# A change to a kernel

A Trainium2 kernel in raw Bass. Each change is traced through the code before it is run; then its result is given, and at the end why.

## The inputs

From the reference program:

~~~python
D_MODEL = 1024
BATCH = 1
SEQ = 512
DEPTH = 1
EPS = 1e-6
NEG = -1e30
A_HEADS = 8
A_KV_HEADS = 2
A_HEAD_DIM = 64
WINDOW = 128
BLOCK = 128
N_BUCKETS = 32
MAX_DISTANCE = 128
B_HEADS = 8
Q_LORA = 384
KV_LORA = 256
NOPE_DIM = 64
ROPE_DIM = 32
V_DIM = 64
ROPE_THETA = 10000.0
A_WIDTH = A_HEADS * A_HEAD_DIM
B_WIDTH = B_HEADS * V_DIM
MIX_WIDTH = A_WIDTH + B_WIDTH
IN_SPLITS = (A_WIDTH, A_KV_HEADS * A_HEAD_DIM, A_KV_HEADS * A_HEAD_DIM, Q_LORA, KV_LORA, ROPE_DIM)
IN_WIDTH = sum(IN_SPLITS)
N_EXPERTS = 16
EXPERT_FF = 1024
CAPACITY_FACTOR = 2
GRID_W = 64
CTX_LEN = 256
N_MIXERS = 2
A_HEADS_2 = 4
A_DK = 128
A_DV = 256
N_DIR = 2
CHUNK = 64
D_FF = 2816
A_PROJ = 2 * A_HEADS_2 * A_DK + A_HEADS_2 * A_DV + D_MODEL + 2 * N_DIR * A_HEADS_2
N_A = sum(1 for i in range(DEPTH) if i % N_MIXERS == 0)
N_B = DEPTH - N_A
_drawn_inputs = setup_inputs
def setup_inputs(seed=0):
    out = dict(first_inputs(seed))
    for name, value in second_inputs(seed + 1).items():
        if name != "x":
            out[name + "_2"] = value
    return out
def setup_inputs(seed=0):
    import zlib
    import numpy as np
    out = dict(_drawn_inputs(seed))
    spreads = {}
    factors = {'a_sink': 8.0,
     'b_mod_2': 3.183,
     'g_mix_2': 3.853,
     'g_ffn_2': 5.35,
     'a_head_gain_2': 8.0,
     'f_b_conv_2': 8.0}
    for name, (base, spread) in spreads.items():
        noise = np.random.default_rng([zlib.crc32(name.encode()), seed]).standard_normal(out[name].shape)
        drawn = base * np.exp(spread * noise) if base else spread * noise
        out[name] = __import__('jax').numpy.asarray(drawn.astype(out[name].dtype))
    for name, factor in factors.items():
        out[name] = (out[name] * factor).astype(out[name].dtype)
    return out
~~~

## The kernel

This version passes the check below. Parts that the changes do not touch are left out, as marked.

~~~python
from contextlib import ExitStack
import math
import numpy as np
import concourse.bass as bass
from concourse import mybir
F32 = mybir.dt.float32
F32R = mybir.dt.float32r
ALU = mybir.AluOpType
ACT = mybir.ActivationFunctionType
AX = mybir.AxisListType
P = 128
S = 512
D = 1024
NT = S // P
KD = D // P
HALF = 512
# ... lines 17 to 33 left out
SLOT = 2048
RINGN = 16
# ... lines 36 to 45 left out
SHARED = {
# ... lines 47 to 49 left out
    "pe_route": "pe_wo pe_h2T pe_lp pe_lg pe_affT pe_posT",
# ... lines 51 to 74 left out
    "act_ctx": "ssqc rscs xc hcT vc",
# ... lines 76 to 81 left out
class Marks:
# ... lines 83 to 90 left out
    def inc(self, name, key=0, by=1):
        shared = SEM_OF.get(name, name)
        self.count[shared] = self.count.get(shared, 0) + by
        self.here[name, key] = self.count[shared]
        return self.sem(name), by
    def at(self, name, key=0):
        return self.sem(name), self.value(name, key)
    def value(self, name, key):
        assert not self.known or (name, key) in self.known, (name, key)
# ... lines 100 to 123 left out
def program(nc, I, out, known):
# ... lines 125 to 129 left out
    with ctx:
        M = Marks(nc, ctx, known)
        inc, at = M.inc, M.at
        base = -(-nc.sbuf_base // 32) * 32
        SB = ctx.enter_context(nc.sbuf_tensor("sb", [P, WORDS], F32))
# ... lines 135 to 144 left out
        def sb(off, *shape):
            n = int(np.prod(shape))
            v = SB[:, off:off + n]
            if len(shape) == 2:
                return v.rearrange("p (a b) -> p a b", a=shape[0])
            if len(shape) == 3:
                return v.rearrange("p (a b c) -> p a b c", a=shape[0], b=shape[1])
            return v
        def view(v, *shape):
            return v.rearrange("p (a b) -> p a b", a=shape[0])
        def bank(b, n=HALF):
            return PS[:, b * HALF:b * HALF + n]
# ... lines 157 to 196 left out
        assert where[0] <= T16, where[0] - T16
        hot, outside, bvec = modrow[:, 0, :], modrow[:, 1, :], modrow[:, 2, :]
        w_in, w_in_lo, w_in_hi = (view(v[:, 0:KD * 1440], KD) for v in (RAW, R_LOW, R_MID))
        w_qb = sb(W_QB, 3, 768)
        w_kvb = sb(W_KVB, 2, 1024)
        w_o = view(place("raw_o", W_O, KD * D, F32)[:, :], KD)
        w_mod = [sb(o, 3072) for o in (0, 3072, 6144, W_O, W_O + 3072)]
        x_res = sb(XR, NT, D)
        xT_hi = [place(f"r_xhi{k}", T16 + k * S, S, F32R) for k in range(KD)]
        xT_lo = [place(f"r_xlo{k}", QKV + k * S, S, F32R) for k in range(KD)]
        junk = sb(QKV + 7168, D)
        zsq = sb(XR, NT, QKW)
        zqk = sb(Z, NT, QKW)
        zr = sb(Z + NT * QKW, NT, ZR)
        cqT = sb(Z, 5, S)
        qTa = sb(QKV, 4, S)
        kz = sb(QKV + 2048, 2, S)
        bias = sb(QKV + 4096, AH, 384)
        pA = sb(XR, 8, 384)
        ptA = sb(T16 + 2048, 4, 384)
        oT = view(place("x_ot", T16, KD * S, F32)[:, :], KD)
        wo_hi, wo_lo = view(R_LOW[:, 0:KD * D], KD), view(R_MID[:, 4096:4096 + KD * D], KD)
        oT_hi = [R_LOW[:, 8192 + k * S:8192 + (k + 1) * S] for k in range(4)] \
            + [place(f"r_oh{k}", o, S, F32R)[:, :] for k, o in enumerate((Z + 4096, Z + 4608, Z + 5120, SPARE))]
        oT_lo = [R_TOP[:, k * S:(k + 1) * S] for k in range(KD)]
        qb = sb(QKV, NT, 768)
        kb = sb(QKV + 3072, NT, 768)
        vb = sb(QKV + 6144, NT, 512)
        pB = [sb(o, S) for o in (SPARE, SPARE + S, SPARE + 2 * S, Z + 4096)]
        pT = [[sb(XR + 2048 * g + 1024 * e, NT, 256) for e in range(2)] for g in range(2)]
        sqB = [sb(XR + 2560, 1280), sb(XR + 1024, 1280)]
        rope_t = sb(XR, 4 * 128)
        qkT_hi, qkT_lo = ([[place(f"r_{part}{j}{h}", o + 1024 * n + 512 * j, S, F32R)[0:BW, :] for j in range(2)]
                           for h, o in enumerate((Z, Z + 2048, RING + 6 * SLOT, RING + 7 * SLOT))] for n, part in enumerate(("bh", "bl")))
        sqA = sb(9216, 2, 4, P)
        sumO = sb(10240, 2, S)
        sqG = sb(11264, 2, 256)
        rO = mxA[:, 0:8]
        h2 = sb(Z, NT, D)
        h2T = sb(QKV + 4096, 2, KD, P)
        g2row = sb(QKV + 6144, D)
        junk2 = sb(SPARE + 512, D)
        lpart = [sb(SPARE + 1536 + P * i, P) for i in range(2)]
        lsel = max8.rearrange("p a b -> p (a b)")
        wr_g = csil
        rows16 = sb(Z + 4096, 2, S)
        scan16, work = rows16[0:16, 0, :], rows16[0:16, 1, :]
        sel = sb(SPARE, S)[0:16, :]
# ... lines 245 to 250 stand in the diff
        h2lo = [place(f"r_h2lo{t}", Z + t * D, D, F32R) for t in range(NT)]
        xeT = sb(Z + 4096, 2, KD, CAP)
        YEHI, YE = QKV + 4096, QKV + 5120
        yehi = place("r_yehi", YEHI, D, F32R)
        yelo = place("r_yelo", YE, D, F32R)
        ye = sb(YE, D)
        xe = place("x_rows", YEHI, D, F32)
        actT = [sb(Z + 4096, 4, P), sb(Z + 5120, 4, P)]
        GT = place("r_gt", SPARE, S, F32R)
        sil = act = sb(SPARE + 512, S)
        onehot = view(place("r_onehot", SPARE + 1024, NT * P, F32R)[:, :], NT)
        MDX = MDV + 1
        vm = sb(12288, 6 * MH, MDX).rearrange("p (t h) c -> p t h c", h=MH)
        kTm = sb(18456, MH, S)
        qTm = sb(20504, MH, S)
        kr = sb(MODROW, MH, NT, MDK)
        krc = sb(SPARE, NCT, MH * MDK)
# ... lines 268 to 274 stand in the diff
        Mn_lo = place("r_mnl", QKV + 6656, S, F32R)[0:36, :]
        ident_r = place("r_id", QKV + 7680, 40, F32R)[0:36, :]
        refs = sb(QKV + 7936, 7, 36)[0:36, :, :]
        gates = sb(Z, 5, ALLN)
        osig = sb(Z, NT, D)
        xs = sb(T16, NT, D)
        ym = sb(T16, NT, D)
        decay = [sb(QKV + 4096, 2, S), sb(QKV, 2, S)]
        qs = [sb(QKV + 5120, 2, S), sb(QKV + 1024, 2, S)]
        kp = [sb(o, 2 * 5, MDK).rearrange("p (d t) c -> p d t c", d=2) for o in (Z + 4096, QKV + 2048)]
        def state_at(h, d, i):
            n = 4 * d + i
            if n == 7:
                return sb(SPARE + 1024 + MDX * (h % 2), MDX)
            return sb((22552, 8192)[h % 2] + MDX * n, MDX)
        ccol, floor = (v.rearrange("p (n d h) -> p n d h", n=NT, d=2) for v in (negA, sumA))
        smalls = st2.rearrange("p a t h -> p (a t h)")
        acol = smalls[:, 0:48].rearrange("p (t d h) -> p t d h", t=6, d=2)
        refcol = smalls[:, 48:80].rearrange("p (i d h) -> p i d h", i=4, d=2)
        gcolm = st.rearrange("p t c -> p (t c)")[:, 0:24].rearrange("p (i d h) -> p i d h", i=3, d=2)
        rM = mxA
        rsv = rs.rearrange("p (n h) -> p n h", h=MH)
        bmrow = sb(QKV + 7168, 2, HALF)
        GATE_AT = [(m // 4, m % 4, n) for n, m in enumerate((4, 5, 10, 11))]
        ga_b = sb(QKV, 2, D)
        gfin = sb(QKV + 2048, D)
        conv = view(CONV[:, :], 3, S)
        def b_unit(u):
            g, j = divmod(u, 4)
            return 2 * (g // 2) + j // 2, 2 * (g % 2) + j % 2
        def a_width(b):
            return (2 if b // 2 in (0, NT - 1) else 3) * P
        PROJ = [("k", 0), ("k", 1), ("q", 0), ("q", 1)] + [("v", j) for j in range(4)] + [("o", j) for j in range(4)]
        def p_raw(n):
            return RAW[:, n % 3 * 2048:(n % 3 + 1) * 2048]
        def p_lo(n):
            return R_LOW[:, n % 3 * 2048:(n % 3 + 1) * 2048]
        def p_hi(n):
            return R_LOW[:, 6144 + n % 3 * 2048:6144 + (n % 3 + 1) * 2048]
        def proj_end(n):
            kind, j = PROJ[n]
            if kind in "vo":
                return ("pe_" + kind, (j // 2, 5 if kind == "v" else 3)) if j % 2 else ("pe_" + kind + "h", j // 2)
            return {"k": ("pe_kc", (j, 1)), "q": ("pe_ql", 2 * j + 1)}[kind]
        hT_hi = [R_H[:, k * S:(k + 1) * S] for k in range(KD)]
        hT_lo, hT_x = ([place(f"r_h{n}{k}", T16 + k * S, S, dt)[:, :] for k in range(KD)] for n, dt in (("l", F32R), ("x", F32)))
        hcT_hi = [R_H[:, 4096 + k * CTXN:4096 + (k + 1) * CTXN] for k in range(KD)]
# ... lines 322 to 361 left out
        bank_of = {}
        EXPERT_ORDER = [("g", 0), ("u", 0), ("g", 1), ("u", 1), ("y", 0), ("y", 1)]
        @block.tensor
        def _(pe):
# ... lines 366 to 403 left out
            for half in range(2):
# ... lines 405 to 407 left out
                for k in range(KD):
# ... lines 409 to 421 left out
                    for i in range(6):
                        t, c, kk = (i // 3, i % 3, k) if half == 0 else (2 + k // 4, (6 * (k % 4) + i) // 8, (6 * k + i) % 8)
                        if kk == 0:
                            nb(("z", t, c), ("z_a" if c == 1 else "z_d", (t, c)))
                        tok, col = slice(t * P, (t + 1) * P), slice(c * ZCH, (c + 1) * ZCH)
                        mm = split_product(bank(bank_of["z", t, c], ZCH), xT_hi[kk][:, tok], xT_lo[kk][:, tok],
                                           w_in_hi[:, kk, col], w_in_lo[:, kk, col], kk == 0, kk == KD - 1)
                        if kk == KD - 1:
# ... lines 430 to 470 left out
            for b in range(8):
# ... lines 472 to 478 left out
                for i in range(4):
                    x = nb(("At", b, i), ("ptA_" + "da"[i % 2], (b, i)), banks=5)
                    pe.wait_ge(*at("Ap", (b, i)))
                    for kk in range(nk):
                        tr = pe.transpose(bank(x)[:, kk * P:(kk + 1) * P], pA[:, 4 * (b % 2) + i, kk * P:(kk + 1) * P], ident)
                    tr.then_inc(*inc("pe_At", (b, i)))
                x = nb(("Ao", b), ("oTa", b), banks=5)
                for i0 in (0, 2):
                    for i in (i0, i0 + 1):
                        pe.wait_ge(*at("ptA_" + "da"[i % 2], (b, i)))
                    for kk in range(nk):
                        for i in (i0, i0 + 1):
                            o = PS[64 * (i % 2):64 * (i % 2) + 64, x * HALF + (i // 2) * P:x * HALF + (i // 2 + 1) * P]
                            mm = pe.matmul(o, zr[:, lo + kk, g * AD:(g + 1) * AD], ptA[:, i, kk * P:(kk + 1) * P],
                                           start=(kk == 0), stop=(kk == nk - 1), skip_group_check=True)
# ... lines 494 to 552 left out
            def b_values(g):
                x = fixed(7, ("Bo", g), ("oTb", g))
                for kk in range(NT):
                    for e in range(2):
                        if kk == 0:
                            pe.wait_ge(*at("ptB", 4 * g + 2 * e + 1))
                        h = 2 * (g // 2) + e
                        mm = pe.matmul(PS[64 * e:64 * e + 64, x * HALF:x * HALF + 256], vb[:, kk, h * VD:(h + 1) * VD],
                                       pT[g % 2][e][:, kk, :], start=(kk == 0), stop=(kk == NT - 1), skip_group_check=True)
                mm.then_inc(*inc("pe_Bo", g))
            def out_squares(i):
                x = fixed(7 if i else 4, ("on", i), ("rO1", i))
                pe.wait_ge(*(at("sumG", 7) if i else at("sumA", 3)))
                for t in range(NT):
                    mm = pe.matmul(bank(x)[:, t:t + 1], sumO[:, i, t * P:(t + 1) * P], ones[:, 0:1], start=True, stop=True)
                mm.then_inc(*inc("pe_on", i))
# ... lines 569 to 571 left out
            out_squares(0)
            for u in range(3):
                b_scores(u)
            for u in range(32):
                if u < 29:
                    b_scores(u + 3)
                x = fixed(3 + u % 2, ("Bt", u), ("ptB", u))
                pe.wait_ge(*at("Bp", u))
                for kk in range(NT):
                    tr = pe.transpose(bank(x)[:, kk * P:(kk + 1) * P], pB[u % 4][:, kk * P:(kk + 1) * P], ident)
                tr.then_inc(*inc("pe_Bt", u))
                if u == 24:
                    turn_mod()
                if u % 8 in (0, 3) and u < 24:
                    b_heads(u // 8 * 2 + u % 8 // 3 + 2)
                if u % 4 == 1 and u > 4:
                    b_values(u // 4 - 1)
            b_values(7)
            def out_product(t, part, hfs=(0, 1)):
                for hf in hfs:
                    x = nb(("wo", t, part, hf), ("x1", (t, part, hf)), banks=7)
                    tok, col = slice(t * P, (t + 1) * P), slice(hf * HALF, (hf + 1) * HALF)
                    for k in range(4 * part, 4 * part + 4):
                        if t == 0 and hf == 0:
                            pe.wait_ge(*at("wol", k))
                            pe.wait_ge(*at("oTl", k))
                        mm = split_product(bank(x), oT_hi[k][:, tok], oT_lo[k][:, tok], wo_hi[:, k, col], wo_lo[:, k, col],
                                           k == 4 * part, k == 4 * part + 3)
                    mm.then_inc(*inc("pe_wo", (t, part, hf)))
            def turn_context(ks):
                for tt in range(NCT):
                    pe.wait_ge(*at("xc", tt))
                for k in ks:
                    if k % 2 == 0:
                        x = nb(("hcT", k // 2), ("hcT", k + 1), banks=7)
                    for tt in range(NCT):
                        o = k % 2 * CTXN + tt * P
                        tr = pe.transpose(bank(x)[:, o:o + P], xc[tt][:, k * P:(k + 1) * P], ident)
                    if k % 2:
                        tr.then_inc(*inc("pe_hcT", k // 2))
            def turn_affinities():
                x2 = nb("affT", ("affT", 0), banks=7)
                pe.wait_ge(*at("aff"))
                for t in range(NT):
                    tr = pe.transpose(PS[0:16, x2 * HALF + t * P:x2 * HALF + (t + 1) * P], aff[:, t, :], ident)
                tr.then_inc(*inc("pe_affT"))
            def context_values():
                pe.wait_ge(*at("w_vc"))
                for k in range(KD):
                    pe.wait_ge(*at("hcT", k))
# ... lines 622 to 628 stand in the diff
                        if k == KD - 1:
                            mm.then_inc(*inc("pe_vc", tt))
            def turn_rows(t, khs=(0, 1)):
                for kh in khs:
                    x = nb(("h2T", t, kh), ("h2T_" + "ad"[kh], t), banks=7)
                    pe.wait_ge(*at("x1", (t, 1, kh)))
                    for k in range(4):
                        tr = pe.transpose(bank(x)[:, k * P:(k + 1) * P], x_res[:, t, (4 * kh + k) * P:(4 * kh + k + 1) * P], ident)
                    tr.then_inc(*inc("pe_h2T", (t, kh)))
            def logit_parts(t):
                pe.wait_ge(*at("h2T_d", t))
                pe.wait_ge(*at("h2T_a", t))
                o = nb(("lp", t), ("lpe", t), banks=7) * HALF
                for k in range(KD):
                    j = k % 4
                    mm = pe.matmul(PS[32 * j:32 * j + 32, o:o + P], wr_g[:, k, :], h2T[:, t % 2, k, :],
                                   start=(k < 4), stop=(k >= 4), skip_group_check=True)
                mm.then_inc(*inc("pe_lp", t))
            def logit_sums(t):
                pe.wait_ge(*at("lpe", t))
# ... lines 649 to 658 stand in the diff
            out_product(1, 1)
            turn_rows(0)
            out_product(2, 1)
            turn_rows(1)
            logit_parts(0)
            out_product(3, 1, (0,))
            turn_rows(2)
            logit_parts(1)
            logit_sums(0)
            out_product(3, 1, (1,))
            logit_parts(2)
            logit_sums(1)
            turn_rows(3)
            logit_sums(2)
            turn_context(range(4))
            logit_parts(3)
            turn_context((4, 5))
            logit_sums(3)
            turn_context((6, 7))
            turn_affinities()
            context_values()
            def run_on(b, count):
                for _ in range(count):
                    pe.matmul(bank(b), h2hi[0][:, 0:P], h2hi[0][:, 0:HALF], start=True, stop=True)
            pe.wait_ge(*at("h2hi", 0))
            x = nb("posT", ("posT", 0), banks=7)
            run_on(x, 6)
            pe.wait_ge(*at("pos"))
            for t in range(NT):
                tr = pe.transpose(bank(x)[:, t * 16:(t + 1) * 16], posr.bitcast(F32)[:, t * P:(t + 1) * P], ident[0:16, 0:16])
            tr.then_inc(*inc("pe_posT"))
            run_on(nb("idle", ("posT", 0), banks=7), 5)
            def gather(i):
                pe.wait_ge(*at("x_onehot", i))
                for hf in range(2):
                    claim(6 + hf, ("x_xe_" + "da"[hf], i))
                    for t in range(NT):
                        if i == 0:
                            pe.wait_ge(*at("h2hi", t))
                            pe.wait_ge(*at("h2lo", t))
                        for part in (h2hi, h2lo):
                            mm = pe.matmul(bank(6 + hf), onehot[:, t, :], part[t][:, hf * HALF:(hf + 1) * HALF],
                                           start=(t == 0 and part is h2hi), stop=(t == NT - 1 and part is h2lo))
                    mm.then_inc(*inc("x_pe_xe", (i, hf)))
                claim(5, ("x_gcol", i))
                for t in range(NT):
                    mm = pe.matmul(bank(5, 16), onehot[:, t, :].bitcast(F32), aff[:, t, :], start=(t == 0), stop=(t == NT - 1))
                mm.then_inc(*inc("x_pe_g", i))
            def turn_xe(i):
                pe.wait_ge(*at("x_xe_d", i))
                pe.wait_ge(*at("x_xe_a", i))
                for j in range(2):
                    claim(6 + j, ("x_xT_" + "da"[j], i))
                    for q in range(4):
                        tr = pe.transpose(bank(6 + j)[:, q * P:(q + 1) * P], xe[:, 512 * j + q:512 * (j + 1):4], ident)
                    tr.then_inc(*inc("x_pe_xT", (i, j)))
            def turn_act(i, e):
                claim(3, ("x_aT", (i, e)))
                pe.wait_ge(*at("x_act", (i, e)))
                for fb in range(4):
                    tr = pe.transpose(bank(3)[:, fb * P:(fb + 1) * P], act[:, fb:512:4], ident)
                tr.then_inc(*inc("x_pe_aT", (i, e)))
            def scatter(i, n):
                t, hf = divmod(n, 2)
                if n == 0:
                    pe.wait_ge(*at("x_GT", i))
                if n < 2:
                    pe.wait_ge(*at("x_yhi", (i, n)))
                    pe.wait_ge(*at("x_ylo", (i, n)))
                b = claim(scatter_bank(i, n), ("x_add", (i, n)))
                pe.matmul(bank(b), GT[:, t * P:(t + 1) * P], yehi[:, hf * HALF:(hf + 1) * HALF], start=True, stop=False)
                pe.matmul(bank(b), GT[:, t * P:(t + 1) * P], yelo[:, hf * HALF:(hf + 1) * HALF],
                          start=False, stop=True).then_inc(*inc("x_pe_sc", (i, n)))
            def weights(i, n, b, lhsT, adds=None):
                for ch in range(4):
                    c = 24 * i + 4 * n + ch
                    if c % 2 == 0:
                        pe.wait_ge(*at(f"w_slot{c % RINGN // 2}", c))
                    for kk in range(2):
                        k = 2 * ch + kk
                        if c == NCHUNK - 1:
# ... lines 740 to 746 stand in the diff
                        scatter(i - 1, adds + ch)
            def tokens(e):
                return lambda k: xeT[:, e, k, :]
            def hidden(e):
                return lambda k: actT[e][:, k % 4, CAP * (k // 4):CAP * (k // 4) + CAP]
            gather(0)
            turn_xe(0)
            for i in range(PAIRS):
                pe.wait_ge(*at("x_xT_d", i))
                pe.wait_ge(*at("x_xT_a", i))
                weights(i, 0, claim(0, ("x_sil", (i, 0))), tokens(0))
                weights(i, 1, claim(1, ("x_act", (i, 0))), tokens(0), adds=0)
                weights(i, 2, claim(2, ("x_sil", (i, 1))), tokens(1), adds=4)
                turn_act(i, 0)
                claim(4, ("x_GT", i))
                pe.wait_ge(*at("x_selcur", i))
                pe.matmul(bank(4), selcur, posr, start=True, stop=True).then_inc(*inc("x_pe_posb", i))
                weights(i, 3, claim(0, ("x_act", (i, 1))), tokens(1))
                if i + 1 < PAIRS:
                    gather(i + 1)
                pe.wait_ge(*at("x_aT", (i, 0)))
                weights(i, 4, claim(1, ("x_ye_a", (i, 0)), ("x_ye_d", (i, 0))), hidden(0))
                turn_act(i, 1)
                if i + 1 < PAIRS:
                    turn_xe(i + 1)
                pe.wait_ge(*at("x_aT", (i, 1)))
                weights(i, 5, claim(2, ("x_ye_a", (i, 1)), ("x_ye_d", (i, 1))), hidden(1))
            pe.wait_ge(*at("x_GT", PAIRS - 1))
            claim(3, ("x_aT", (PAIRS - 1, 1)))
            for _ in range(9):
                pe.matmul(bank(3), GT[:, 0:P], GT[:, :], start=True, stop=True)
            owner[3] = ()
            for n in range(8):
                scatter(PAIRS - 1, n)
            turn[0] = 0
            lat = hT_hi, hT_lo, S
            con = hcT_hi, hcT_lo, CTXN
            def gate_parts(hi, lo, n, name):
                x = nb("p" + name, ("gp" + name[1], 0))
                for n_, h in enumerate((hi, lo)):
                    for k in range(KD):
                        mm = pe.matmul(PS[0:32, x * HALF:x * HALF + n], wg_both[:, k, :], h[k],
                                       start=(n_ == 0 and k == 0), stop=(n_ == 1 and k == KD - 1))
                mm.then_inc(*inc("pe_p" + name))
            def gate_sums(n, name):
                x = nb(name, (name, 0))
# ... lines 793 to 846 left out
            def m_columns():
# ... lines 848 to 851 left out
                for n, rows in enumerate(blocks):
                    tr = pe.transpose(bank(x)[:, n * 36:(n + 1) * 36], rows, ident[0:36, 0:36])
# ... lines 854 to 889 left out
            def wide_product(kind, j, tt, rows, t, parts):
# ... lines 891 to 893 left out
                hi, lo, c = rows[0], rows[1], slice(t * P, (t + 1) * P)
# ... lines 895 to 904 left out
            for m_, (kind, j) in enumerate(PROJ):
# ... lines 906 to 924 left out
                elif kind in "kq":
# ... lines 926 to 1062 left out
            for q, (kind, j) in enumerate(PIECES):
# ... lines 1064 to 1071 left out
                elif kind == "up":
# ... lines 1073 to 1080 left out
                elif j == 4:
# ... lines 1082 to 1100 left out
        def _(eng):
# ... lines 1102 to 1106 left out
            def rows(dst, r, name, n):
                eng.dma_start(dst[r:r + n, :], I[name].rearrange("a (r c) -> (a r) c", c=P)).then_inc(*inc("vec1_in", "last", 16))
            eng.dma_start(v1[C_LN1:C_LN1 + 8, :], I["ln1_g"].rearrange("a (r c) -> (a r) c", c=P)).then_inc(*inc("ln1_in", 0, 16))
            rows(v1, C_CQ, "cq_norm_g", 3)
            rows(v1, C_CKV, "ckv_norm_g", 2)
            rows(v1, C_OA, "out_a_g", 4)
            rows(v1, C_OB, "out_b_g", 4)
            rows(v1, C_GMIX, "g_mix_2", 8)
            rows(v1, C_GFFN, "g_ffn_2", 8)
            rows(v1, C_BMOD, "b_mod_2", 48)
            rows(v1, C_C, "c_2", 8)
# ... lines 1118 to 1318 left out
            def context_cols(ks):
                for k in ks:
                    eng.wait_ge(*at("pe_hcT", k // 2))
                    o = k % 2 * CTXN
                    act_(hcT[:, k, :], bank(bank_of["hcT", k // 2])[:, o:o + CTXN], ACT.Identity, scale=gsc[:, k:k + 1],
                         bias=mc[:, 1, k:k + 1]).then_inc(*inc("hcT", k))
            for t in range(NT):
# ... lines 1326 to 1345 left out
                if t == 0:
                    eng.wait_ge(*at("xc_in"))
                    for tt in range(NCT):
                        if tt:
                            eng.wait_ge(*at("ssqc", tt - 1))
                        act_(sb(SLOT_AT[7], D), xc[tt], ACT.Square, accum_out=ssq[:, 12 + tt:13 + tt]).then_inc(*inc("ssqc", tt))
# ... lines 1352 to 1362 left out
            for tt in range(NCT):
                eng.wait_ge(*at("pe_vc", tt))
                copy(vc[:, tt, :], bank(bank_of["vc", tt])).then_inc(*inc("vc", tt))
# ... lines 1366 to 1636 left out
        def _(eng):
# ... lines 1638 to 1838 left out
            mean_eps(rO[:, 0:4], bank(bank_of["on", 0], 4), HALF).then_inc(*inc("rO1", 0))
            def b_normalise(u):
                eng.wait_ge(*at("Be", u))
                ve.reciprocal(sumB[:, u:u + 1], sumB[:, u:u + 1]).then_inc(*inc("Brec", u))
                eng.wait_ge(*at("Brec", u))
                ve.tensor_scalar(pB[u % 4], pB[u % 4], sumB[:, u:u + 1], None, ALU.mult).then_inc(*inc("Bp", u))
            for u in range(3):
                b_max(u)
            b_normalise(0)
            for u in range(32):
                if u < 31:
                    b_normalise(u + 1)
                if u < 29:
                    b_max(u + 3)
                if u % 8 in (2, 5) and u < 24:
                    b_rest(u // 8 * 2 + u % 8 // 5 + 2)
                if u >= 16 and u % 4 == 0:
                    sum_b(u // 4 - 2)
                if u == 24:
                    mod_cols()
                if 9 <= u < 19 and u % 3 == 0:
                    wo_rest((u - 9) // 3)
                if u in (10, 13, 16, 19):
                    o_rest((u - 10) // 3)
            sum_b(6)
            sum_b(7)
            for k in range(4, KD):
                wo_rest(k)
                o_rest(k)
            eng.wait_ge(*at("pe_on", 1))
            mean_eps(rO[:, 4:8], bank(7, 4), HALF).then_inc(*inc("rO1", 1))
            eng.wait_ge(*at("rO2"))
            ve.reciprocal(rO, rO).then_inc(*inc("rO3"))
            eng.wait_ge(*at("rO3"))
            ve.tensor_reduce(lsel, ident.rearrange("p (j c) -> p c j", j=4)[:, 0:16, :], AX.X, ALU.add).then_inc(*inc("lsel"))
            eng.wait_ge(*at("x_again"))
            eng.wait_ge(*at("g2_in"))
            def rows_evac(t):
                eng.wait_ge(*at("pe_h2T", (t, 1)))
                if t >= 2:
                    eng.wait_ge(*at("pe_lp", t - 2))
                ve.tensor_copy(h2T[:, t % 2, 4:8, :], bank(bank_of["h2T", t, 1]).rearrange("p (k q) -> p k q", k=4)).then_inc(*inc("h2T_d", t))
            def h2_rest(t):
                eng.wait_ge(*at("h2hi", t))
                ve.tensor_tensor(h2lo[t][:, :], h2[:, t, :], h2hi[t][:, :].bitcast(F32), ALU.subtract).then_inc(*inc("h2lo", t))
            def x1_add(t, part, hf):
                o = x_res[:, t, hf * HALF:(hf + 1) * HALF]
                if part:
                    eng.wait_ge(*at("x1", (t, 0, hf)))
# ... lines 1888 to 1895 stand in the diff
                if t == 1:
                    eng.wait_ge(*at("ssqc", NCT - 1))
                    mean_eps(rs[:, 12:14], ssq[:, 12:14], D).then_inc(*inc("rsce"))
                for hf in range(2):
                    x1_add(t, 1, hf)
                    if hf == 0:
                        eng.wait_ge(*at("ssq2", (t, 0)))
                        mean_eps(rs[:, c], ssq[:, 4 + 2 * t:5 + 2 * t], D).then_inc(*inc("rs2h", t))
                        if t == NT - 1:
                            rows_evac(2)
                            h2_rest(2)
                if t in (1, 2):
                    rows_evac(t - 1)
                if t == 1:
                    eng.wait_ge(*at("rscs"))
                    ve.reciprocal(rs[:, 12:14], rs[:, 12:14]).then_inc(*inc("rsc"))
                eng.wait_ge(*at("rs2h", t))
                eng.wait_ge(*at("ssq2", (t, 1)))
                ve.scalar_tensor_tensor(rs[:, c], ssq[:, 5 + 2 * t:6 + 2 * t], 1.0 / D, rs[:, c], ALU.mult, ALU.add).then_inc(*inc("rs2e", t))
                if t == NT - 1:
                    rows_evac(3)
                eng.wait_ge(*at("rs2s", t))
                ve.reciprocal(rs[:, c], rs[:, c]).then_inc(*inc("rs2", t))
                eng.wait_ge(*at("rs2", t))
                for hf in range(2):
                    s_ = slice(hf * HALF, (hf + 1) * HALF)
                    ve.scalar_tensor_tensor(h2[:, t, s_], x_res[:, t, s_], rs[:, c], g2row[:, s_], ALU.mult, ALU.mult).then_inc(*inc("h2", (t, hf)))
                if t in (1, 2):
                    h2_rest(t - 1)
            eng.wait_ge(*at("pe_lg", 3))
            lgt = bank(7, 64).rearrange("p (t e) -> p t e", t=NT)
            ve.tensor_tensor(tmp64, lgt, rs[:, 4:8].unsqueeze(2).broadcast_to([P, NT, 16]), ALU.mult).then_inc(*inc("lgw"))
            eng.wait_ge(*at("lgw"))
            ve.tensor_reduce(sm4[:, 0:4], tmp64, AX.X, ALU.max).then_inc(*inc("lgx"))
            eng.wait_ge(*at("lgx"))
            ve.tensor_tensor(tmp64, tmp64, sm4[:, 0:4].unsqueeze(2).broadcast_to([P, NT, 16]), ALU.subtract).then_inc(*inc("lgm"))
            eng.wait_ge(*at("lge"))
            ve.tensor_reduce(sm4[:, 4:8], tmp64, AX.X, ALU.add).then_inc(*inc("lgs"))
            eng.wait_ge(*at("lgs"))
            ve.reciprocal(sm4[:, 4:8], sm4[:, 4:8]).then_inc(*inc("lgr"))
            eng.wait_ge(*at("lgr"))
            ve.tensor_tensor(aff, tmp64, sm4[:, 4:8].unsqueeze(2).broadcast_to([P, NT, 16]), ALU.mult).then_inc(*inc("aff"))
            eng.wait_ge(*at("affT"))
            for r in range(CAP // 8):
                if r:
                    eng.wait_ge(*at("topk", 2 * r - 1))
                ve.max(max8[0:16, r % 2, :], work).then_inc(*inc("topk", 2 * r))
# ... lines 1943 to 2092 left out
                ve.tensor_tensor_scan(TM, CC, CC, 0.0, ALU.max, ALU.max).then_inc(*inc("mm"))
                eng.wait_ge(*at("mm"))
                ve.tensor_tensor(BC, BC, TM, ALU.add).then_inc(*inc("bm"))
            def m_rows():
# ... lines 2097 to 2113 left out
                ve.tensor_copy(gates[bwd, 1, 0:S], gates[bwd, 4, CTXN:ALLN][:, ::-1]).then_inc(*inc("cn", "rows"))
                eng.wait_ge(*at("cn", "rows"))
# ... lines 2116 to 2336 left out
        def _(eng):
# ... lines 2338 to 2340 left out
            def rows(dst, r, name, n):
                eng.dma_start(dst[r:r + n, :], I[name].rearrange("a (r c) -> (a r) c", c=P)).then_inc(*inc("vec_in", "last", 16))
            eng.dma_start(v2[C_CONV:C_CONV + 66, :], I["f_w_conv_2"].rearrange("a k (r c) -> (a k r) c", c=P)).then_inc(*inc("vec_in", "last", 16))
            rows(v2, C_BCONV, "f_b_conv_2", NF)
            rows(v2, C_HG, "a_head_gain_2", 8)
            rows(v2, C_LN2, "ln2_g", 8)
# ... lines 2347 to 2368 left out
            eng.wait_ge(*at("hcT", KD - 1))
            eng.dma_start(hc_dram, hcT.rearrange("p k q -> p (k q)")).then_inc(*inc("hc_out", 0, 16))
            eng.wait_ge(*at("vc", NCT - 1))
            eng.dma_start(vc_dram, vc.rearrange("p t f -> p (t f)")).then_inc(*inc("vc_out", 0, 16))
# ... lines 2373 to 2417 left out
                eng.wait_ge(*at("ym", 12 + t))
                a = eng.tensor_tensor(v, v, osig[:, t, 3 * MDV:4 * MDV], ALU.mult)
            a.then_inc(*inc("yo"))
            for a in range(2):
                cols = slice(256 * a, 256 * a + 256)
                for k in range(0, KD, 2):
                    eng.wait_ge(*at("hh", (a, k)))
                    eng.tensor_tensor(hF_lo[k][:, cols], hF_x[k][:, cols], hF_hi[k][:, cols].bitcast(F32), ALU.subtract).then_inc(*inc("hl", (a, k)))
            for f in range(NF):
                eng.wait_ge(*at("gh", f))
                eng.tensor_tensor(g_lo(f), conv[:, f % 3, :], g_hi(f).bitcast(F32), ALU.subtract).then_inc(*inc("gl_lo", f))
        @block.sync
        def _(sp):
            sp.dma_start(SB[:, PERS:PERS + P + CAP + 1 + 128], I["const_a"]).then_inc(*inc("const_in", 0, 16))
            xv = I["x"].rearrange("a (t p) d -> p (a t) d", p=P)
            for t in range(NT):
                sp.dma_start(x_res[:, t, :], xv[:, t, :]).then_inc(*inc(f"x_in{t}", 0, 16))
            wv = I["w_in"].rearrange("a (k p) n -> p (a k) n", p=P)
            for j in range(5):
                k = slice(W_PART[j], W_PART[j + 1])
                sp.dma_start(w_in[:, k, :], wv[:, k, :]).then_inc(*inc(f"w_in{j}", 0, 16))
                if j == 1:
                    sp.dma_start(modrow[0:32, 0:2, :].rearrange("p a b -> p (a b)"), I["const_b"][0:32, :]).then_inc(*inc("hot_in", 0, 16))
                    sp.dma_start(relb[0:32, :], I["rel_bias"]).then_inc(*inc("relb_in", 0, 16))
            sp.wait_ge(*at("bvec_out"))
            sp.dma_start(bias, bass.AP(bvec_dram.tensor, P - 1, [[S - 1, P], [P * S, AH], [1, 384]])).then_inc(*inc("bias_in", 0, 16))
            wm = I["w_mod_2"].rearrange("a (k p) n -> p (a k) n", p=P)
            sp.wait_ge(*at("pe_z", (3, 2)))
            for m in range(16):
                if m == 14:
                    sp.dma_start(w_qb, I["w_qb"].rearrange("a (k p) n -> p (a k) n", p=P)).then_inc(*inc("w_qb", 0, 16))
                    sp.dma_start(w_kvb, I["w_kvb"].rearrange("a (k p) n -> p (a k) n", p=P)).then_inc(*inc("w_kvb", 0, 16))
                    sp.dma_start(wr, I["w_router"].rearrange("a (k p) n -> p (a k) n", p=P)).then_inc(*inc("wr_in", 0, 16))
                if m >= 5:
                    sp.wait_ge(*at("pe_mod", m - 5))
                sp.dma_start(w_mod[m % 5], wm[:, m // 2, (m % 2) * 3072:(m % 2 + 1) * 3072]).then_inc(*inc(f"w_mod{m % 5}", m, 16))
            sp.wait_ge(*at("pe_mod", 14))
            sp.dma_start(w_o, I["w_o"].rearrange("a (k p) n -> p (a k) n", p=P)).then_inc(*inc("w_o", 0, 16))
            experts = [I[n].rearrange("a e (c p j) f -> (a e) c p (j f)", p=P, j=4) for n in ("w_gate", "w_up", "w_down")]
            def expert_load(c, halves=None):
                kind, e = EXPERT_ORDER[c % 24 // 4]
                s = c % RINGN
                rows = experts["guy".index(kind)][c // 24 * 2 + e, c % 4 // 2]
                if RINGN <= c < 2 * RINGN or c == NCHUNK - 2:
                    for i in range(2):
                        sp.wait_ge(*at("x_used", c + i - RINGN))
# ... lines 2464 to 2475 stand in the diff
                        sp.dma_start(sb(RING_AT[s + i], SLOT), rows[:, i * SLOT:(i + 1) * SLOT]).then_inc(*inc(f"w_slot{s // 2}", c, 16))
            sp.wait_ge(*at("pe_Bo", 7))
            sp.dma_start(x_res, xv).then_inc(*inc("x_again", 0, 16))
            sp.dma_start(g2row, I["ln2_g"].broadcast_to([P, D])).then_inc(*inc("g2_in", 0, 16))
            for r, j4, i in GATE_AT:
                sp.dma_start(bmrow[32 * j4:32 * j4 + 1, r - 1, :], I["b_mod_2"][:, (4 * r + j4) * HALF:(4 * r + j4 + 1) * HALF]).then_inc(*inc("bmod_in", 0, 16))
            sp.wait_ge(*at("pe_on", 1))
            expert_load(10, (1,))
# ... lines 2484 to 2502 stand in the diff
            expert_load(4)
            sp.wait_ge(*at("pe_hcT", KD // 2 - 1))
            expert_load(12, (0,))
            sp.wait_ge(*at("pe_vc", "half"))
            expert_load(6, (0,))
            sp.wait_ge(*at("pe_vc", NCT - 1))
            expert_load(6, (1,))
            sp.wait_ge(*at("hc_out"))
            expert_load(12, (1,))
            for c in range(RINGN, NCHUNK, 2):
                expert_load(c)
            ow = I["a_w_out_2"].rearrange("a (k p) n -> p (a k) n", p=P)
            uw = I["f_w_up_2"].rearrange("a (k p) n -> p (a k) n", p=P)
            freed = {8: proj_end(11), 9: ("pe_w2", (0, 3)), 10: ("pe_w2", (1, 3))}
            for q in range(3, len(PIECES)):
                freed[8 + q] = piece_end(q - 3)
            def piece(n):
                dst = view(w_raw(n - 8), KD)
                if n in freed:
                    sp.wait_ge(*at(*freed[n]))
                if PIECES[n - 8][0] == "up":
                    lo = PIECES[n - 8][1] * 256
                    sp.dma_start(dst[:, :, 0:256], uw[:, :, lo:lo + 256]).then_inc(*inc(f"big{n % 3}", n, 16))
                    sp.dma_start(dst[:, :, 256:512], uw[:, :, FF + lo:FF + lo + 256]).then_inc(*inc(f"big{n % 3}", n, 16))
                else:
                    f0 = 4 * PIECES[n - 8][1]
                    nf = min(4, NF - f0)
                    sp.dma_start(view(w_raw(n - 8), 4)[:, 0:nf, :], dwn[:, f0:f0 + nf, :]).then_inc(*inc(f"big{n % 3}", n, 16))
            dwn = I["f_w_down_2"].rearrange("a (f p) n -> p (a f) n", p=P)
            for n, (kind, j) in enumerate(PROJ):
                sp.wait_ge(*(at(*proj_end(n - 3)) if n >= 3 else at("x_used", NCHUNK - 10 + n)))
                if n == 3:
                    for t in range(NCT):
                        sp.dma_start(vm[:, t, 0:2, 0:MDV], vc_dram[:, t * HALF:(t + 1) * HALF].rearrange("p (h c) -> p h c", h=2)).then_inc(*inc("vc_in", 0, 16))
                if kind in "kq":
                    lo = {"k": 512, "q": 0}[kind] + 256 * j
                    rows = view(p_raw(n), KD), aw[:, :, lo:lo + 256]
                else:
                    lo = {"v": 1024, "o": 2048}[kind] + HALF * (j // 2)
                    rows = view(p_raw(n), 4), aw[:, j % 2 * 4:j % 2 * 4 + 4, lo:lo + HALF]
                sp.dma_start(*rows).then_inc(*inc(f"proj{n % 3}", n, 16))
                if n == 1:
                    sp.wait_ge(*at("x_used", NCHUNK - 5))
                    for i in range(2):
                        sp.dma_start(hc_half[i][:, :], hc_dram[:, 4 * CTXN * i:4 * CTXN * (i + 1)]).then_inc(*inc("hc_in", 0, 16))
            sp.wait_ge(*at(*proj_end(11)))
# ... lines 2549 to 2585 left out
~~~

## The check

Each version is built for the chip and then run in the instruction-level simulator with its race detector on. The run must end, and the outputs must be finite and agree with the reference within bounds. A version can fail by a data race, a semaphore race, a deadlock, NaN or inf, wrong values, a read of memory that it has not written, or a refusal by the build. The simulator fills memory that was never written with NaN and refuses most reads of bytes that still belong to an earlier tile. The race detector takes semaphore waits and drains, with what follows from them, as order. Queue order serves between TensorE's matmuls and transposes, except in the row-tile case below; on another engine it does not order a compute instruction's write after an earlier compute instruction's read, whatever the distance. It also counts as data races, when nothing orders them, two engines on one PSUM bank and 32-partition quadrant, reads included; two matmuls from different row tiles of one tiling mode into one bank and quadrant; and two Pool instructions in which different Q7 cores both read or both write the same 16 partitions, the cores being counted from each operand's start partition. A wait on an engine's compute instruction covers its earlier compute instructions. Most reads of SBUF or PSUM bytes last written under another tensor's name are refused, padding included.

## Change 1, to the kernel above

~~~diff
--- before.py
+++ after.py
@@ -245,6 +245,16 @@
         SLOT_AT = [RING + SLOT * n for n in range(12)] + [T16, T16 + SLOT]
         RING_AT = SLOT_AT[10:14] + [MODROW, QKV + 6144] + SLOT_AT[0:10]
         ring = [sb(o, 2, D) for o in RING_AT]
+        BY_COLS = (0, 6, 8, 14)
+        def cols_place(s):
+            pair = s - s % 2
+            assert RING_AT[pair + 1] == RING_AT[pair] + SLOT
+            return sb(RING_AT[pair], 4, D)[:, :, s % 2 * HALF:(s % 2 + 1) * HALF]
+        def expert_cols(c, kk, hf):
+            s = c % RINGN
+            if c < 2 * RINGN and s - s % 2 in BY_COLS:
+                return cols_place(s)[:, 2 * kk + hf, :]
+            return ring[s][:, kk, hf * HALF:(hf + 1) * HALF]
         posr = place("r_posr", TABS, S, F32R)[0:16, :]
         selcur = place("r_selcur", SELCUR, P, F32R)[0:16, :]
         h2hi = [place(f"r_h2hi{t}", QKV + t * D, D, F32R) for t in range(NT)]
@@ -268,7 +278,7 @@
         xc = [sb(SLOT_AT[6], D), sb(SLOT_AT[6] + D, D)]
         hcT = sb(SLOT_AT[7], KD, CTXN)
         vc = sb(YE, NCT, HALF)
-        w_vc = sb(SLOT_AT[0], KD, HALF)
+        w_vc = [cols_place(6 + i) for i in range(2)]
         xn = sb(12288, NT, D)
         Mn = sb(QKV + 7168, S)[0:36, :]
         Mn_hi = place("r_mnh", QKV + 6144, S, F32R)[0:36, :]
@@ -622,7 +632,7 @@
                     for tt in range(NCT):
                         if k == 0:
                             nb(("vc", tt), ("vc", tt), banks=7)
-                        mm = pe.matmul(bank(bank_of["vc", tt]), hcT[:, k, tt * P:(tt + 1) * P], w_vc[:, k, :],
+                        mm = pe.matmul(bank(bank_of["vc", tt]), hcT[:, k, tt * P:(tt + 1) * P], w_vc[k // 4][:, k % 4, :],
                                        start=(k == 0), stop=(k == KD - 1))
                         if k == KD // 2 - 1 and tt == NCT - 1:
                             mm.then_inc(*inc("pe_vc", "half"))
@@ -649,10 +659,11 @@
                 o = 7 * HALF + 16 * t
                 pe.matmul(PS[:, o:o + 16], lpart[t % 2], lsel, start=True, stop=True).then_inc(*inc("pe_lg", t))
             pe.wait_ge(*at("wr_g"))
-            for t in range(NT):
-                out_product(t, 0)
-                if t == 0:
-                    out_squares(1)
+            for hf in range(2):
+                for t in range(NT):
+                    out_product(t, 0, (hf,))
+                    if (hf, t) == (0, 1):
+                        out_squares(1)
             claim(7, ("lgw", 0))
             pe.wait_ge(*at("lsel"))
             out_product(0, 1)
@@ -740,7 +751,7 @@
                             pe.wait_ge(*at(f"w_last{kk}"))
                         for hf in range(2):
                             mm = pe.matmul(PS[64 * hf:64 * hf + 64, b * HALF:(b + 1) * HALF], lhsT(k),
-                                           ring[c % RINGN][:, kk, hf * HALF:(hf + 1) * HALF],
+                                           expert_cols(c, kk, hf),
                                            start=(k == 0), stop=(k == KD - 1), skip_group_check=True)
                     mm.then_inc(*inc("x_used", c))
                     if adds is not None and i:
@@ -1888,8 +1899,8 @@
                 eng.wait_ge(*at("pe_wo", (t, part, hf)))
                 ve.scalar_tensor_tensor(o, bank(bank_of["wo", t, part, hf]), rO[:, 4 * part + t:4 * part + t + 1], o,
                                         ALU.mult, ALU.add).then_inc(*inc("x1", (t, part, hf)))
-            for t in range(NT):
-                for hf in range(2):
+            for hf in range(2):
+                for t in range(NT):
                     x1_add(t, 0, hf)
             for t in range(NT):
                 c = slice(4 + t, 5 + t)
@@ -2464,12 +2475,17 @@
                         if c == NCHUNK - 2 and i == 1:
                             for kk in range(2):
                                 sp.dma_start(sb(RING_AT[s + 1] + kk * D, D), rows[:, SLOT + kk * D:SLOT + (kk + 1) * D]).then_inc(*inc(f"w_last{kk}", 0, 16))
+                        elif s in BY_COLS:
+                            sp.dma_start(cols_place(s + i), rows[:, i * SLOT:(i + 1) * SLOT].rearrange("p (a b) -> p a b", a=4)).then_inc(*inc(f"w_slot{s // 2}", c, 16))
                         else:
                             sp.dma_start(sb(RING_AT[s + i], SLOT), rows[:, i * SLOT:(i + 1) * SLOT]).then_inc(*inc(f"w_slot{s // 2}", c, 16))
                     return
                 if c >= RINGN:
                     sp.wait_ge(*at("x_used", c + 1 - RINGN))
-                if halves is None and RING_AT[s + 1] == RING_AT[s] + SLOT:
+                if c < RINGN and s in BY_COLS:
+                    for i in halves or (0, 1):
+                        sp.dma_start(cols_place(s + i), rows[:, i * SLOT:(i + 1) * SLOT].rearrange("p (a b) -> p a b", a=4)).then_inc(*inc(f"w_slot{s // 2}", c, 16))
+                elif halves is None and RING_AT[s + 1] == RING_AT[s] + SLOT:
                     sp.dma_start(sb(RING_AT[s], 2 * SLOT), rows).then_inc(*inc(f"w_slot{s // 2}", c, 16))
                 else:
                     for i in halves or (0, 1):
@@ -2484,19 +2500,21 @@
             for t in range(NCT):
                 sp.dma_start(xc[t], I["ctx_2"][0, t * P:(t + 1) * P, :]).then_inc(*inc("xc_in", 0, 16))
             aw = I["a_w_in_2"].rearrange("a (k p) n -> p (a k) n", p=P)
-            sp.wait_ge(*at("pe_wo", (3, 0, 1)))
-            sp.dma_start(w_vc, aw[:, :, 1024:1024 + HALF]).then_inc(*inc("w_vc", 0, 16))
+            for i in range(2):
+                sp.wait_ge(*at("pe_wo", (3, 0, i)))
+                sp.dma_start(w_vc[i], aw[:, 4 * i:4 * i + 4, 1024:1024 + HALF]).then_inc(*inc("w_vc", 0, 16))
+                expert_load(14, (i,))
             sp.dma_start(wg, I["a_w_in_2"].rearrange("a (k p) n -> p (a k) n", p=P)[:, :, 3072:3088]).then_inc(*inc("wg_in", 0, 16))
-            expert_load(14)
             expert_load(10, (0,))
             expert_load(2, (0,))
             sp.wait_ge(*at("gate_row"))
             for r, j4, i in GATE_AT:
                 sp.dma_start(gate_dram[i // 2:i // 2 + 1, (i % 2) * HALF:(i % 2 + 1) * HALF], modrow[32 * j4:32 * j4 + 1, r, :]).then_inc(*inc("gate_out", 0, 16))
-            sp.wait_ge(*at("pe_wo", (3, 1, 1)))
-            expert_load(0)
+            for i in range(2):
+                sp.wait_ge(*at("pe_wo", (3, 1, i)))
+                expert_load(0, (i,))
+                expert_load(8, (i,))
             expert_load(2, (1,))
-            expert_load(8)
             sp.wait_ge(*at("gate_out"))
             sp.wait_ge(*at("pe_lp", NT - 1))
             sp.wait_ge(*at("h2", (NT - 1, 1)))
~~~

### Trace

1. Hunks in order.
   - Hunk 1 adds `BY_COLS = (0, 6, 8, 14)`, `cols_place` and `expert_cols`: views over ring slot pairs.
   - Hunk 2 makes `w_vc` two views, `cols_place(6)` and `cols_place(7)`.
   - Hunk 3 indexes `w_vc[k // 4][:, k % 4, :]`.
   - Hunk 4 runs part 0 of `out_product` half by half, with `out_squares(1)` after (0, 1).
   - Hunk 5 makes the expert matmul read `expert_cols(c, kk, hf)`.
   - Hunk 6 reorders the part 0 `x1_add` calls.
   - Hunk 7 adds column-wise DMAs to both branches of `expert_load`.
   - Hunk 8 splits the `w_vc` load and the loads of chunks 14, 0 and 8 by half, behind `pe_wo (3, part, i)`.

2. Geometry. `RING_AT = SLOT_AT[10:14] + [MODROW, QKV + 6144] + SLOT_AT[0:10]`, so pair 0 is SLOT_AT[10], [11]; pair 6 is [0], [1]; pair 8 is [2], [3]; pair 14 is [8], [9]. All are 2048 words apart, so the assert holds. `cols_place(14)` is four rows of 512 words at offsets 0, 1024, 2048 and 3072 from RING_AT[14]. Rows 2 and 3 therefore lie inside RING_AT[15]. `cols_place(15)` is the other 512 columns of the same four rows.

3. Does the column layout hold the same elements? A half of `rows` has 2048 words in the order kk*1024 + hf*512 + x. The rearrange `"p (a b) -> p a b", a=4` gives a = 2*kk + hf, and the reader takes `cols_place(s)[:, 2 * kk + hf, :]`. These agree wherever both sides use the column form.

4. Part 0 order. PE issues (t, hf) as (0,0), (1,0), (2,0), (3,0), then (0,1) to (3,1). VectorE runs `for hf in range(2): for t in range(NT): x1_add(t, 0, hf)`, the same order. The waits on `wol` and `oTl` sit at t == 0 and hf == 0, still the first product. Each call takes one bank from seven; the eighth product can wait on `x1 (0, 0, 0)`, the first VectorE add. `out_squares(1)` still follows two products, and VectorE's wait on `pe_on` 1 precedes its adds without needing any product past the second. No cycle appears.

5. Hunk 8 waits. `pe_wo (3, 0, 0)` is the fourth product, after which every part 0 read of columns 0:512 is done. `pe_wo (3, 0, 1)` closes the other half. For part 1 the calls are (0,1), (1,1), (2,1), then `out_product(3, 1, (0,))`, so `(3, 1, 0)` covers all half 0 reads. The placement of `R_LOW` and `R_MID` is among the left-out lines, but four rows of D with one column half match what `wo_hi` and `wo_lo` release under each wait. The two `w_vc` DMAs total 32, and PE's `at("w_vc")` names the last count, so full completion is awaited.

6. `w_vc` release. `pe_vc "half"` is raised at k == 3 on the last tt, after all reads of `w_vc[0]`; `expert_load(6, (0,))` then overwrites exactly `cols_place(6)`. `expert_load(6, (1,))` follows the last `pe_vc`. Sound.

7. Second lap, c = 16 to 31. c = 16 has s = 0. For i = 0 the SP queue waits on `x_used` 0 and writes `cols_place(0)`; chunk 1, still possibly being read, occupies the other columns. The reader has c < 2 * RINGN, hence the column form. c = 22, 24 and 30 go the same way. c = 32 waits on `x_used` 17, so the whole pair is free, and it loads in row form, while `expert_cols(32, …)` returns `ring[0]`. Sound.

8. The last chunk pair. The first branch is entered on `RINGN <= c < 2 * RINGN or c == NCHUNK - 2`. Can the new `elif s in BY_COLS` be met there with a late chunk? The definition of NCHUNK is left out, but `c // 24 * 2 + e` must address 16 experts with 24 chunks per pair, giving 8 pairs and NCHUNK = 192. Then c = 190 and s = 190 % 16 = 14, which is in `BY_COLS`.

9. Follow c = 190, i = 0. `c == NCHUNK - 2 and i == 1` is false, so `elif s in BY_COLS` is taken. It has no bound on c, whereas the other `expert_load` branch has `c < RINGN` and the reader has `c < 2 * RINGN`. The DMA goes to `cols_place(14)`, whose rows 2 and 3 are RING_AT[15] + 0..511 and + 1024..1535.
   - The wait just before it is `x_used` at 190 + 0 - 16 = 174. Chunk 175 was loaded at c = 174 in row form, and PE reads it from `ring[15]`, whose hf = 0 columns are those very words.
   - The SP queue's previous ring wait, at c = 188, is on `x_used` 173. Nothing makes this DMA wait for 175, so its write and PE's reads of chunk 175 are unordered.

10. The i = 1 pass then waits on `x_used` 175 and issues `sb(RING_AT[s + 1] + kk * D, D)` for kk = 0 and 1. Those cover RING_AT[15] + 0..1023 and + 1024..2047, overlapping rows 2 and 3 of the i = 0 DMA. No wait on the first DMA's completion lies between them. The Trainium skill, page "DMA: Bandwidth & Descriptors", says that DMAs issued on one queue are not ordered with each other and that only the completion semaphore orders them. This is a second unordered pair, write against write.

11. Values as well. `expert_cols(190, kk, hf)` has c >= 32 and returns `ring[14][:, kk, hf * HALF:…]`. The new words sit at offsets 0 and 1024 only within that slot: offset 0 holds (kk 0, hf 0), but offset 1024 holds (kk 0, hf 1) where (kk 1, hf 0) is expected. Offsets 512 and 1536 still hold chunk 174. The last pair's down product would be wrong even if the overlaps happened to resolve harmlessly.

12. Weighing. The layout, the first two laps, the reordering and the `w_vc` split close. The tail load of chunk 190 does not: it writes half of slot 15 behind a wait that covers only chunk 174, and overlaps the `w_last` DMAs. Both pairs lack an order on every schedule, so the race detector should object as that DMA meets the reads of chunk 175, before any output is compared. The wrong layout is the later fault behind it. The forecast is a data race.

Verdict before the run: it fails with a data race (chance of passing: 4 in 100).

### Result

The version failed with a data race.

~~~text
RaceCondition: Single-core race (core 0)
WRITE(sb) without proper synchronization with prior op READ(sb) which is PE instruction #2467, but this WRITE is only synchronized with PE instructions through #2464. The current op is SDMA packets on HWDGE queue of SP (qSPDynamicHW) engines 0,1,2,3,4,5,6,7,8,9,10,11,12,13,14,15 (#169 on engine 0).
Prior Instruction I-3537 :  PE Matmult out=[dt.float32@ps_set+512:[[4096, 64], [1, 512]]] in=[dt.float32@sb_set+18432:[[53190, 128], [1, 512]], dt.float32@sb_set+41856:[[53190, 128], [1, 64]]] start_tensor_calc=False stop_tensor_calc=False tile_size=(128, 64) tile_position=(0, 0) 
Current Instruction I-11382 :  SP DMACopy wait:S[pe_moe]>=286 out=[dt.float32@sb_set+16384:[[53190, 128], [1024, 4], [1, 512]]] in=[dt.float32@in_w_down_set+16252928:[[4096, 128], [512, 4], [1, 512]]] queue=qSPDynamicHW mode=Copy oob_is_err=True cce_op=AluOpType.bypass single_packet=False ant_dge_precooked=True  update:S[w_slot7]+=16
~~~

## Trying a fix

Step 9 found it. sb+16384 is RING_AT[14]; w_down offset 16252928 = 15*1048576 + 524288, chunk 190. PE #2467 reads sb+18432, chunk 175; `x_used` 174 covers only #2464. `elif s in BY_COLS` needs the reader's `c < 2 * RINGN`, restoring chunk 190's row form.

~~~diff
--- before.py
+++ after.py
@@ -2476,5 +2476,5 @@
                             for kk in range(2):
                                 sp.dma_start(sb(RING_AT[s + 1] + kk * D, D), rows[:, SLOT + kk * D:SLOT + (kk + 1) * D]).then_inc(*inc(f"w_last{kk}", 0, 16))
-                        elif s in BY_COLS:
+                        elif c < 2 * RINGN and s in BY_COLS:
                             sp.dma_start(cols_place(s + i), rows[:, i * SLOT:(i + 1) * SLOT].rearrange("p (a b) -> p a b", a=4)).then_inc(*inc(f"w_slot{s // 2}", c, 16))
                         else:
~~~

Chunk 190's first DMA now fills only RING_AT[14] behind `x_used` 174, and the `w_last` pair alone fills slot 15 behind `x_used` 175. The reader's `ring[14]` matches that layout. Increment counts stay the same, and no space is added. Column loads remain for laps one and two, which ran before this fault without complaint. What remains is a value error or a late race that the stop hid; neither follows from the printed lines. Chance of passing: 93 in 100.

The patched version passed the check.

The run confirms the cure: with `c < 2 * RINGN` the tail load keeps to its own slot, and the outputs agree with the reference (the patched version was not run on a chip). No wait is added, and the column loads of laps one and two stay, so nothing the change set out to do is given up. No printed line needs the same bound. Hunks 4 and 8 passed only together with the rest.

## Why change 1 failed

The deciding rule is the check's: a DMA's write needs a wait that covers another engine's earlier read of its words. Before the change, the `else` line `sb(RING_AT[s + i], SLOT)` kept each write inside the slot whose reader its wait covers. A chip would be harmed (not run): `expert_cols` reads chunk 190 as rows from `ring[14]`, where column-form words lie, whatever the timing.

The trace in hindsight. The forecast was right. Steps 8 and 9 decided it and hold.

NCHUNK = 192 was inferred in step 8, since its definition is left out; the source offset in the message agrees with it. Step 5 rested partly on the unseen placement of `R_LOW` and `R_MID`; the pass of the patched version bears it out. The overlap with the `w_last` DMAs (step 10) and the wrong layout (step 11) were not reached by the failing run; the patched version has neither, since chunk 190 goes to slot 14 in row form and only chunk 191 goes to slot 15.

To carry over. When a change gives some ring slots a second layout, compare the chunk bound on every load branch with the bound in the reader, and run the special tail chunk through them by hand. A write spread over a slot pair needs a wait covering the readers of both slots in the words it touches.
